# A change to a kernel

A Trainium2 kernel in raw Bass. Each change is traced through the code before it is run; then its result is given, and at the end why.

## The inputs

From the reference program:

~~~python
D_MODEL = 1024
BATCH = 1
SEQ = 256
DEPTH = 2
N_META = 16
BLOCK = 128
PAD = BLOCK - N_META
ROPE_THETA = 10000.0
NORM_EPS = 1e-6
MASK_VALUE = -1e30
MLA_HEADS = 8
MLA_Q_LORA = 256
MLA_KV_LORA = 128
MLA_NOPE = 64
MLA_ROPE = 32
MLA_V = 64
MLA_QK = MLA_NOPE + MLA_ROPE
SB_HEADS = 8
SB_HEAD_DIM = 64
DIFF_HEADS = 4
DIFF_HEAD_DIM = 64
DIFF_V_DIM = 2 * DIFF_HEAD_DIM
N_BRANCHES = 3
MLA_OUT = MLA_HEADS * MLA_V
SB_OUT = SB_HEADS * SB_HEAD_DIM
DIFF_QK = DIFF_HEADS * 2 * DIFF_HEAD_DIM
DIFF_OUT = DIFF_HEADS * DIFF_V_DIM
BRANCH_WIDTH = MLA_OUT + SB_OUT + DIFF_OUT
D_FF = 4 * D_MODEL
IN_SIZES = (MLA_Q_LORA, MLA_KV_LORA, MLA_ROPE,
            SB_OUT, SB_OUT, SB_OUT,
            DIFF_QK, DIFF_QK, DIFF_OUT,
            N_BRANCHES * D_MODEL)
IN_COLS = sum(IN_SIZES)
GRID_W = 64
CTX_LEN = 256
N_MIXERS = 4
MIX_RET, MIX_NAT, MIX_POOL, MIX_SWA = 0, 1, 2, 3
N_RET = len(range(MIX_RET, DEPTH, N_MIXERS))
N_NAT = len(range(MIX_NAT, DEPTH, N_MIXERS))
def setup_inputs(seed=0):
    out = dict(first_inputs(seed))
    for name, value in second_inputs(seed + 1).items():
        if name != "x":
            out[name + "_2"] = value
    return out
def setup_inputs(seed=0):
    import zlib
    import numpy as np
    out = dict(_drawn_inputs(seed))
    spreads = {}
    factors = {'ln1_g': 2.728,
     'mla_cq_norm_g': 8.0,
     'mla_ckv_norm_g': 8.0,
     'mla_q_norm_g': 8.0,
     'mla_k_norm_g': 8.0,
     'diff_q_norm_g': 5.307,
     'diff_k_norm_g': 5.942,
     'diff_lambda': 3.595,
     'diff_out_norm_g': 5.27,
     'gate_b': 8.0,
     'b_mod_2': 8.0,
     'norm_g_2': 8.0,
     'ret_gn_g_2': 8.0,
     'nat_rpb_2': 64.0,
     'final_norm_g_2': 8.575}
    for name, (base, spread) in spreads.items():
        noise = np.random.default_rng([zlib.crc32(name.encode()), seed]).standard_normal(out[name].shape)
        drawn = base * np.exp(spread * noise) if base else spread * noise
        out[name] = jnp.asarray(drawn.astype(out[name].dtype))
    for name, factor in factors.items():
        out[name] = (out[name] * factor).astype(out[name].dtype)
    return out
~~~

## The kernel

This version passes the check below. Parts that the changes do not touch are left out, as marked.

~~~python
from contextlib import ExitStack, contextmanager
import math
import numpy as np
import concourse.bass as bass
from concourse import mybir
F32 = mybir.dt.float32
F32R = mybir.dt.float32r
ACT = mybir.ActivationFunctionType
ALU = mybir.AluOpType
AX = mybir.AxisListType.X
P = 128
D = 1024
NC = D // P
NX, NM, NCTX = 256, 16, 256
T1 = NX + NM
# ... lines 16 to 19 left out
MH, MQK, MNOPE, MROPE, MV = 8, 96, 64, 32, 64
# ... lines 21 to 31 left out
C_ONES, C_ID, C_ROW, C_P96, C_P128, C_TRI = (P * i for i in range(6))
C_ROW2 = C_ROW + 63
C_MSK = 6 * P
# ... lines 35 to 38 left out
C_DS = C_DC + T1
C_RS = C_DS + T1
# ... lines 41 to 45 left out
PL = 52
(P_LN1, P_LN2, P_CQ, P_CKV, P_MQ, P_MK, P_DQ, P_DK, P_LAM, P_DO, P_GB) = (0, 8, 16, 18, 19, 20, 21, 22, 23, 27, 28)
# ... lines 48 to 51 left out
P_DEC = P_GN + RH * RV // P
P_FG = P_DEC + 2 * RH
P_N = P_FG + NC
QT = ((0, 128), (128, 128), (256, 16))
XP = NM + T1
XQT = tuple((NM + c0, n) for c0, n in QT)
# ... lines 58 to 69 stand in the diff
def parts(n, cuts):
    at = (0,) + cuts + (n,)
# ... lines 72 to 77 stand in the diff
NORM_PARTS = {T1: ((6, 0, 3),), T2: ((6, 0, 2), (4, 2, 2)), NX: ((6, 0, 2),)}
MOD_W = 512
MOD_LATE = 8
class Count:
    def __init__(self):
        self.static, self.reg, self.per, self.entry = 0, None, 0, 0
    def add(self, n=1):
        self.static += n
    def value(self, less=0):
        s = self.static - less
        return s if self.reg is None or not self.per else self.reg * self.per + s
# ... lines 89 to 94 left out
class Lane:
# ... lines 96 to 99 left out
    def count(self, sem):
        return self.seen.setdefault(sem.name, Count())
    def take(self, sem, n=1, lag=0):
        c = self.count(sem)
        c.add(n)
        if c.reg is not None or c.static > lag:
            self.eng.wait_ge(sem, c.value(lag))
    def settle(self, sem):
        c = self.count(sem)
        if c.reg is not None or c.static:
            self.eng.wait_ge(sem, c.value())
# ... lines 111 to 123 left out
def build_program(nc, t):
    ctx = ExitStack()
    with ctx:
        base = 16512
        place = [base]
        def sb(name, floats, dt=F32, at=None):
            if at is None:
                at = place[0]
                place[0] += 32 * -(-floats // 8)
            return nc.alloc_sbuf_tensor_at(name, [P, floats], dt, offset=at)
        def sem(name):
            return ctx.enter_context(nc.semaphore(name))
# ... lines 136 to 142 left out
        whi = sb("whi", RAW * PW, F32R)
        modraw, modprod = sb("modraw", 2 * MOD_W), sb("modprod", MOD_W)
        sq = sb("sq", 2 * T2)
        tmp = sb("tmp", 2 * T2)
        rs = sb("rs", T2)
        con = sb("con", C_N)
        par = sb("par", P_N)
        modv = sb("modv", DEPTH * MODT * 2)
        modsum, eps = sb("modsum", 8), sb("eps", 1)
        arena0 = place[0]
        assert arena0 % 2048 == xhi_at % 2048, (arena0, xhi_at)
# ... lines 154 to 160 stand in the diff
            return nc.alloc_sbuf_tensor_at(name, [P, floats], dt, offset=arena0 + 4 * at)
        qm, km = ar("qm", 0, 8 * T1), ar("km", 8 * T1, 8 * T1)
        o = 16 * T1
        sbq, sbk, dfq, dfk = (ar(n, o + 4 * T1 * i, 4 * T1) for i, n in enumerate(("sbq", "sbk", "dfq", "dfk")))
        o += 16 * T1
        vm, vs, vd = (ar(n, o + 1536 * i, 1536) for i, n in enumerate(("vm", "vs", "vd")))
# ... lines 167 to 172 left out
        krope = ar("krope", outs1 + 2560 + 3 * T1, T1)
        dout, dsq = ar("dout", 16 * T1, 4 * T1), ar("dsq", 20 * T1, 4 * T1)
        att = ar("att", o, 2624)
# ... lines 176 to 216 left out
        ps = ctx.enter_context(nc.psum_tensor("ps", [P, 8 * 512], F32))
        def bank(b, lo=0, hi=512, p0=0, p1=P):
            return ps[p0:p1, b * 512 + lo:b * 512 + hi]
        landed = [sem(f"panel_landed{i}") for i in range(RAW)]
        mod_landed = [sem(f"mod_panel_landed{i}") for i in range(2)]
        bias_in = [sem(f"bias_landed{i}") for i in range(4)]
        bank_free = [sem(f"bank_evacuated{i}") for i in range(BANKS)]
        meta_front = sem("meta_tokens_in_front")
        par_in, more_in = sem("parameters_landed"), sem("x_second_half_landed")
        const_in, tables_in, small_in, up_in, ctx_in, rtab_in, out_in, bias_made = (
            sem(n) for n in ("constants_landed", "tables_landed", "x_landed", "mla_up_weights_landed", "context_landed", "retention_tables_landed", "output_stored", "bias_by_column_stored"))
        hi_split, lo_split, panel_done, tile_done, cond_in = (
            sem(n) for n in ("weights_hi_split", "weights_lo_split", "panel_products_done", "tile_inside_panel_done", "condition_landed"))
        eps_set, silu_c, mod2_ready, mod_step = (sem(n) for n in ("eps_set", "silu_c_ready", "gains_and_gates_ready", "modulation_steps"))
        acc_ready, sc_used, gate_ready = sem("squares_accumulated"), sem("attention_scores_masked"), sem("gates_ready")
        diag_ready, rs_spread = sem("inverse_rms_on_diagonals"), sem("inverse_rms_on_all_partitions")
        sq_ready, first_half_added, stat_done, root_done, rs_ready, nx_ready, nhi_ready, nlo_ready = (
            sem(n) for n in ("squares_ready", "first_half_of_last_residual_added", "square_sums_done", "roots_done", "inverse_rms_ready", "normed_ready", "normed_hi_ready", "normed_lo_ready"))
        part_d, part_hi, part_lo = (sem(n) for n in ("hidden_ready", "hidden_hi_ready", "hidden_lo_ready"))
# ... lines 236 to 243 stand in the diff
            sem("stick_" + n) for n in ("scores_copied", "log", "softplus", "suffix_sums", "exponent", "weights"))
        lam_prod, lam_ps, lam_e, do_sq, do_ps, do_rs, do_inv, do_b, do_out = (
            sem("diff_" + n) for n in ("lambda_products", "lambda_sums", "lambda_exps", "out_squares", "out_square_sums", "out_roots", "out_inverse_roots", "out_roots_broadcast", "out_normed"))
        dk_e, rope_ready, r_arg, r_e, r_s, r_p, r_o, r_vc, r_acc, r_sq, r_var, r_rs, r_gn = (
            sem("retention_" + n) for n in ("decay_exp", "rope", "decay_exponents", "decays", "scores", "decayed_scores", "out", "values_centred", "squares_added", "squares", "square_sums", "roots", "normed"))
        n_qk, n_s, n_mx, n_e, n_p, n_t, n_pt, n_o, n_hi, n_lo = (
            sem("neighbour_" + n) for n in ("projections_copied", "scores", "biased_and_row_maxima", "exps", "probs", "transposed", "transposed_copied", "out", "out_hi", "out_lo"))
        wide_free, bias_win = sem("wide_tiles_evacuated"), sem("bias_windowed")
        fin_ready = sem("output_chunk_ready")
# ... lines 253 to 261 left out
        def wait_tile(lane, n):
            lane.eng.wait_ge(bank_free[n % BANKS], n // BANKS + 1)
# ... lines 264 to 298 left out
        def _(pool):
            pool.memset(eps[:, :], EPS).then_inc(eps_set, 1)
# ... lines 301 to 341 left out
            for hh in range(NH):
                if hh >= 4 and hh % 2 == 0:
                    pool.wait_ge(n_mx, 4 * (hh // 2 - 1))
                for b in range(2):
                    src = t["skew"]
# ... lines 347 to 358 left out
        def _(pe):
# ... lines 360 to 488 left out
            def stats_last(T):
                sums_last(T)
                stay_busy(4, 7, 0)
                for i, c0 in enumerate(NORM_TILES[T]):
                    lane.take(diag_ready)
                    pe.matmul(bank(5 if c0 < 2 * P else 7, c0, c0 + P), ones, sq[:, i * P:(i + 1) * P], start=True, stop=True).then_inc(rs_spread, 1)
# ... lines 495 to 548 left out
            def up(x):
# ... lines 550 to 552 left out
                for i in range(2 * MH + 3):
# ... lines 554 to 561 left out
                    else:
                        c0, n = QT[i - 2 * MH]
                        last = pe.matmul(bank(b, 0, 512, 0, n), cqkv[:, 2 * T1 + c0:2 * T1 + c0 + n], wv, start=True, stop=True)
                    last.then_inc(up_done, 1)
                    if i in UP_FILL:
                        feature(T1, x, T1, 0)
            def units():
                held = []
                def filler(n):
                    if n < 8:
                        feature(T1, c0=0)
                        return
# ... lines 574 to 590 stand in the diff
                    if p1 != MNOPE:
                        perm = (C_P128 if p1 == P else C_P96) + p0
                        lane.take(u_rot, lag=2)
                        last = pe.matmul(bank(4 + u % 2, 0, T1, p0, p1), con[p0:p1, perm:perm + p1 - p0], tens[p0:p1, i * T1:(i + 1) * T1], start=True, stop=True)
                    last.then_inc(u_ps, 1)
                    if u in UNIT_FILL[1:]:
                        filler(UNIT_FILL.index(u))
                lane.settle(u_rot)
                return filler
            def scores(b, q, k, w0, p0, rows):
                def s(c0, n, k0, kn_, out0):
                    return pe.matmul(bank(b, out0, out0 + kn_, 0, n), q[p0:p0 + rows, w0 + c0:w0 + c0 + n], k[p0:p0 + rows, w0 + k0:w0 + k0 + kn_], start=True, stop=True)
# ... lines 603 to 622 left out
            def values(b, v, v0, dv, p0, pt, out0=0):
# ... lines 624 to 627 left out
                pe.matmul(out(128, 256), v[:, 512 + v0:512 + v0 + dv], att[:, pt + 256:pt + 384], start=False, stop=True).then_inc(o_ready, 1)
            pe.wait_ge(eps_set, 2)
            stay_busy(34)
            for layer in range(DEPTH):
# ... lines 632 to 644 left out
                feature(T1, plain, T1, 0)
                feature(T1, plain, T1, 0)
                low_rank_roots()
                feature(T1, plain, T1, 0)
                up(plain)
                lane.take(nhi_ready, NC)
# ... lines 651 to 657 stand in the diff
                    filler(n)
                lane.take(u_out, 6)
                def stick_scores(hh):
                    p0, w0 = 64 * (hh % 2), hh // 2 * T1
                    if hh:
                        lane.take(z_ready)
                    for c0, n, out0 in ((0, 128, 0), (128, 128, 272), (256, 16, 416)):
                        last = pe.matmul(bank(4, out0, out0 + T1 - c0, 0, n), sbk[p0:p0 + 64, w0 + c0:w0 + c0 + n], sbq[p0:p0 + 64, w0 + c0:w0 + T1], start=True, stop=True)
                    last.then_inc(s_ready, 1)
                def latent_values(c):
                    b = new_bank()
                    for rows, v0, lo, hi, pt in ((16, 1024, 0, 272, 384), (P, 0, 0, 256, 0), (P, 512, 128, 256, 256)):
                        for j in range(2):
                            v, w_ = v0 + (2 * c + j) * MV, PT + j * 656 + pt
                            last = pe.matmul(bank(b, lo, hi, 64 * j, 64 * j + 64), vm[0:rows, v:v + MV], att[0:rows, w_:w_ + hi - lo], start=(rows == 16), stop=(v0 == 512))
# ... lines 673 to 758 left out
                for hh in range(DH):
                    pe.matmul(bank(4 + hh, 0, T1), ident[0:DH, hh:hh + 1].broadcast_to([DH, P]), rs[0:DH, 0:T1], start=True, stop=True).then_inc(do_b, 1)
# ... lines 761 to 772 left out
            def block2():
# ... lines 774 to 799 left out
                for r in range(RH):
# ... lines 801 to 816 left out
                    pe.matmul(bank(7), ones, sq[:, 0:T2], start=True, stop=True).then_inc(r_var, 1)
# ... lines 818 to 888 left out
        def _(act):
            lane = Lane(act)
            def split():
# ... lines 892 to 895 left out
                act.activation(whi[:, s * PW:(s + 1) * PW], raw[:, s * PW:(s + 1) * PW], ACT.Copy).then_inc(hi_split, 1)
# ... lines 897 to 921 left out
            def squares(m, T):
                if m >= 3:
                    lane.take(acc_ready)
                act.activation(sq[:, (m % 2) * T2:(m % 2) * T2 + T] if m else tmp[:, 0:T], h[:, m * T2:m * T2 + T], ACT.Square).then_inc(sq_ready, 1)
            def squares_part(m, c0):
# ... lines 927 to 929 left out
                act.activation(sq[:, s:s + NX], h[:, m * T2 + c0:m * T2 + c0 + NX], ACT.Square).then_inc(sq_ready, 1)
            def root(T):
                lane.count(acc_ready).add()
                for b, i0, n in NORM_PARTS[T]:
                    lane.take(stat_done)
                    act.activation(sm[:, 48 + i0:48 + i0 + n], bank(b, i0 * SUM_W, (i0 + n) * SUM_W).rearrange("p (n x) -> p n x", x=SUM_W)[:, :, 0], ACT.Sqrt, bias=eps[:, 0:1], scale=1.0 / D).then_inc(root_done, 1)
            def norm(T, shifts=None, then=None, between=None):
# ... lines 937 to 940 left out
                for c in range(NC):
                    if between:
                        between(c)
                    if shifts is None:
                        lane.take(nx_ready)
                        act.activation(xhi[:, c * w:c * w + T], tmp[:, (c % 2) * T2:(c % 2) * T2 + T], ACT.Copy).then_inc(nhi_ready, 1)
# ... lines 947 to 952 left out
            def residual(K, T, norm_=None, gain=None, fold=False, dst=xhi):
                norm_ = T if norm_ is None else norm_
                for m, (ends, inside) in enumerate(residual_tiles_of(K)):
# ... lines 956 to 968 left out
                    elif norm_:
                        evacuated()
                        if gain is not None:
                            act.activation(dst[:, m * T1:m * T1 + T], h[:, m * T2:m * T2 + T], ACT.Identity, scale=par[:, gain + m:gain + m + 1]).then_inc(nhi_ready, 1)
# ... lines 973 to 979 left out
            for m in range(NC):
                if m % (NC // 2) == 0:
                    act.wait_ge(more_in if m else small_in, 16)
                act.activation(uhi[:, m * T1:(m + 1) * T1], h[:, m * T2:m * T2 + T1], ACT.Identity, scale=par[:, P_LN1 + m:P_LN1 + m + 1]).then_inc(nhi_ready, 1)
# ... lines 984 to 994 left out
            def normed_hi(c):
                lane.take(nx_ready)
                act.activation(xhi[:, c * XP + NM:(c + 1) * XP], tmp[:, (c % 2) * T2:(c % 2) * T2 + T1], ACT.Copy).then_inc(nhi_ready, 1)
            for layer in range(DEPTH):
                root(T1)
                T = width1(layer)
                first = lane.tile.static
                for i in range(NC):
# ... lines 1003 to 1006 left out
                    if i == 2:
                        for j in range(3):
                            wait_tile(lane, first + j)
                        act.activation(sq[:, 0:3 * T1], cqkv[:, :], ACT.Square).then_inc(low_sq, 1)
                    elif i == 4:
                        if layer == 0:
# ... lines 1013 to 1019 stand in the diff
                    if i % 2 == 0:
                        if i < MH:
                            act.activation(qm[0:MQK, i * T1:(i + 1) * T1], bank(b, 0, T1, 0, MQK), ACT.Copy).then_inc(bank_free[b], 1)
                        elif i < 2 * MH:
                            j = i - MH
                            act.activation(km[0:MNOPE, j * T1:(j + 1) * T1], bank(b, 0, T1, 0, MNOPE), ACT.Copy).then_inc(bank_free[b], 1)
                        else:
                            j = i - 2 * MH
                            n = QT[j][1]
                            act.activation(vm[0:n, j * 512:(j + 1) * 512], bank(b, 0, 512, 0, n), ACT.Copy).then_inc(bank_free[b], 1)
# ... lines 1030 to 1038 left out
                def filler(n):
# ... lines 1040 to 1045 left out
                    if n < 8:
                        b = lane.tile.slot(BANKS)
                        dst = (sbq, sbk)[n // 4]
                        act.activation(dst[:, (n % 4) * T1:(n % 4 + 1) * T1], bank(b, 0, T1), ACT.Copy, scale=(0.125, 1.0)[n // 4]).then_inc(bank_free[b], 1)
                        lane.tile.add()
                    else:
                        for j, (c0, m) in enumerate(QT):
                            b = lane.tile.slot(BANKS)
# ... lines 1054 to 1074 stand in the diff
                    if u in (KROPE + 1, KROPE + 2):
                        act.activation(sq[MNOPE:MQK, c0:c0 + T1], sq[MNOPE:MQK, (KROPE % 3) * T1:(KROPE % 3 + 1) * T1], ACT.Copy)
                    wait_tile(lane, made[u])
# ... lines 1078 to 1103 stand in the diff
                    act.activation(sm[:, DK + 8:DK + 16], sm[:, DK:DK + 8], ACT.Exp, scale=-1.0).then_inc(dk_e, 1)
                for n in range(len(UNIT_FILL), 15):
                    filler(n)
                def exps(at, a):
                    lane.take(sm_ready)
                    for i, (c0, n, rows) in enumerate(((0, 144, 128), (144, 272, 128), (416, 16, 16))):
                        v = att[0:rows, at + c0:at + c0 + n]
                        last = act.activation(v, v, ACT.Exp, bias=sm[0:rows, a * 3 + i:a * 3 + i + 1], accum_out=sm[0:rows, 12 + a * 3 + i:13 + a * 3 + i])
                    last.then_inc(e_ready, 1)
                gates_in = iter(GATE_ORDER)
                def gate():
# ... lines 1115 to 1119 left out
                    act.activation(tens[:, at:at + T], bank(b, 0, T), ACT.Identity, bias=par[:, g + i:g + i + 1]).then_inc(bank_free[b], 1)
                    lane.tile.add()
                def pair_hi(c):
                    b = lane.tile.slot(BANKS)
                    act.activation(ohi[:, c * T1:(c + 1) * T1], bank(b, 0, T1), ACT.Copy).then_inc(ohi_ready, 1)
                    lane.tile.add()
                def stick_pair_hi(c):
# ... lines 1127 to 1129 left out
                    act.activation(ohi[:, c * T1:c * T1 + NX], bank(b, NM, T1), ACT.Copy).then_inc(ohi_ready, 1)
# ... lines 1131 to 1133 left out
                for hh in range(MH):
# ... lines 1135 to 1140 left out
                    act.activation(att[:, pt:pt + 384], bank(6, 0, 384), ACT.Copy).then_inc(ptc_ready, 1)
# ... lines 1142 to 1145 left out
                def softplus(hh):
                    zs, ls = stick_bufs(hh)
                    lane.take(z_ready)
                    for v, w_ in zip(zs, ls):
                        act.activation(w_, v, ACT.Abs).then_inc(astep, 1)
                    lane.take(astep, 2)
                    for w_ in ls:
                        act.activation(w_, w_, ACT.Exp, scale=-1.0).then_inc(astep, 1)
# ... lines 1154 to 1166 left out
                for hh in range(SH):
# ... lines 1168 to 1170 left out
                    act.activation(zs[1], zs[1], ACT.Exp).then_inc(stick_ready, 1)
# ... lines 1172 to 1183 left out
                for hh in range(DH):
# ... lines 1185 to 1187 left out
                    act.activation(att[:, 1728:1728 + 384], bank(6, 0, 384), ACT.Copy).then_inc(ptc_ready, 1)
                    act.activation(att[0:16, 1728 + 384:1728 + 656], bank(7, 0, 272, 0, 16), ACT.Copy).then_inc(ptm_ready, 1)
# ... lines 1190 to 1194 left out
                    act.activation(dout[:, hh * T1:(hh + 1) * T1], bank(b, 0, T1), ACT.Copy).then_inc(bank_free[b], 1)
                    lane.tile.add()
                lane.take(do_ps)
                act.activation(rs[0:DH, 0:T1], bank(4, 0, T1, 0, DH), ACT.Sqrt, bias=eps[0:DH, 0:1], scale=1.0 / P).then_inc(do_rs, 1)
# ... lines 1199 to 1209 left out
                for hh in range(DH):
                    lane.take(do_out)
                    c = 8 + hh
                    act.activation(ohi[:, c * T1:(c + 1) * T1], dout[:, hh * T1:(hh + 1) * T1], ACT.Copy).then_inc(ohi_ready, 1)
                for mp, br in BRANCH_ORDER:
# ... lines 1215 to 1220 left out
                    for j in range(2):
                        m = 2 * mp + j
                        lane.take(part_d)
                        act.activation(mhi[:, m * T1:m * T1 + T], mrg[:, (mp % 2 * 2 + j) * T1:(mp % 2 * 2 + j) * T1 + T], ACT.Copy).then_inc(part_hi, 1)
                lane.count(part_lo).add(NC)
                residual(NC, T, gain=layer * PL + P_LN2, fold=True)
                def relu(i):
                    b = lane.tile.slot(BANKS)
                    v = tmp[:, (b % 2) * T2:(b % 2) * T2 + T]
                    if T == NX:
                        evacuated()
                        act.activation(v, v, ACT.Relu).then_inc(astep, 1)
                    else:
                        act.activation(v, bank(b, 0, T), ACT.Relu).then_inc(bank_free[b], 1)
                def hidden_hi(i):
                    b = lane.tile.slot(BANKS, -1)
                    lane.take(part_d)
                    act.activation(col(fhi, i, T1, T), sq[:, (b % 2) * T2:(b % 2) * T2 + T], ACT.Copy).then_inc(part_hi, 1)
                def squared(i, lag=2):
# ... lines 1240 to 1245 left out
                    act.activation(sq[:, (b % 2) * T2:(b % 2) * T2 + T], tmp[:, (b % 2) * T2:(b % 2) * T2 + T], ACT.Square).then_inc(part_d, 1)
# ... lines 1247 to 1272 left out
            def swiglu(layer, j, T):
# ... lines 1274 to 1277 left out
                def pair(i):
# ... lines 1279 to 1285 left out
                    act.activation(col(ghi, i, T2, T), sq[:, (b // 2) * T2:(b // 2) * T2 + T], ACT.Copy).then_inc(part_hi, 1)
                def pair_apart(i, split_now=True):
# ... lines 1288 to 1300 left out
                    act.activation(col(ghi, i, T2, T), w_, ACT.Copy).then_inc(part_hi, 1)
# ... lines 1302 to 1312 left out
            def block2():
# ... lines 1314 to 1318 left out
                def qk_copy(i0):
                    def body(i):
                        b = lane.tile.slot(BANKS)
                        hd, c = divmod(i, 2)
                        act.activation(qk2[:, (hd * 4 + i0 + c) * T2:(hd * 4 + i0 + c + 1) * T2], bank(b), ACT.Copy, scale=1.0 if i0 == 0 else RQK ** -0.5).then_inc(bank_free[b], 1)
# ... lines 1324 to 1329 left out
                def decay(r):
# ... lines 1331 to 1333 left out
                    act.activation(tmp[:, 0:512], rtab[:, R_G:R_G + 512], ACT.Exp, scale=sm[:, DK + 36 + r:DK + 37 + r]).then_inc(r_e, 1)
                for g in range(4):
                    for _ in range(3):
                        next_panel()
                    def evacuate():
                        for tt in range(4):
                            b = lane.tile.slot(BANKS)
                            if tt % 2 == 0:
                                dst = v2[:, g * 2048 + tt * 512:g * 2048 + (tt + 1) * 512]
                                if g == 1:
                                    act.activation(dst, bank(4 + tt), ACT.Copy).then_inc(wide_free, 1)
# ... lines 1345 to 1392 left out
                def evacuate():
                    for tt in range(4):
                        b = lane.tile.slot(BANKS)
                        if tt % 2 == 0:
                            act.activation(vn[:, tt * D:tt * D + 512], bank(b), ACT.Copy).then_inc(bank_free[b], 1)
                        lane.tile.add()
                def evacuate_wide():
                    for tt in (0, 2):
                        act.activation(vn[:, tt * D + 512:(tt + 1) * D], bank(4 + tt), ACT.Copy).then_inc(wide_free, 1)
# ... lines 1402 to 1406 left out
                def projected(i):
# ... lines 1408 to 1410 left out
                    if i % 2:
                        act.activation(kn[:, c * T2:(c + 1) * T2], bank(b), ACT.Copy).then_inc(n_qk, 1)
                    else:
                        act.activation(qn[:, c * NX:(c + 1) * NX], bank(b, 0, NX), ACT.Copy, scale=64 ** -0.5).then_inc(n_qk, 1)
                def nat_exp(g):
                    for j in range(2):
# ... lines 1417 to 1419 left out
                        act.activation(v, v, ACT.Exp, bias=sm[:, a:a + 1], scale=-1.0, accum_out=sm[:, 6 + a:7 + a]).then_inc(n_e, 1)
                def nat_hi(c):
                    act.wait_ge(n_o, 2 * c + 2)
                    act.activation(nhi[:, c * NX:(c + 1) * NX], bank(N_OUT + c % 2, 0, 256), ACT.Copy).then_inc(n_hi, 1)
# ... lines 1424 to 1429 left out
                for g in range(NH):
# ... lines 1431 to 1436 left out
                    for j in range(2):
                        act.wait_ge(n_t, 2 * g + j + 1)
                        act.activation(npt[:, j * 512:(j + 1) * 512], bank(N_TR + j), ACT.Copy).then_inc(n_pt, 1)
# ... lines 1440 to 1450 left out
        def _(dve):
            lane = Lane(dve)
            def step(ins):
                ins.then_inc(dstep, 1)
                lane.take(dstep)
# ... lines 1456 to 1485 left out
            def inverse_roots(T):
                for b, i0, n in NORM_PARTS[T]:
                    lane.count(stat_done).add()
                    lane.take(root_done)
                    dve.reciprocal(sm[:, 52 + i0:52 + i0 + n], sm[:, 48 + i0:48 + i0 + n]).then_inc(dstep if i0 + n < len(NORM_TILES[T]) else rs_ready, 1)
                    lane.take(dstep if i0 + n < len(NORM_TILES[T]) else rs_ready)
                    for i in range(i0, i0 + n):
                        dve.tensor_scalar(sq[:, i * P:(i + 1) * P], con[:, C_ID:C_ID + P], sm[:, 52 + i:53 + i], None, ALU.mult).then_inc(diag_ready, 1)
            def fold_roots(T):
# ... lines 1495 to 1497 left out
                dve.reciprocal(sm[:, 52:52 + n], sm[:, 48:48 + n]).then_inc(rs_ready, 1)
                lane.take(rs_ready)
                for i in range(n):
                    dve.tensor_scalar(rs[:, i * P:(i + 1) * P], con[:, C_ID:C_ID + P], sm[:, 52 + i:53 + i], None, ALU.mult).then_inc(diag_ready, 1)
# ... lines 1502 to 1528 left out
            def accumulate(m, T):
# ... lines 1530 to 1532 left out
                dve.tensor_tensor(tmp[:, 0:T], tmp[:, 0:T], sq[:, (m % 2) * T2:(m % 2) * T2 + T], ALU.add).then_inc(acc_ready, 1)
                lane.count(acc_ready).add()
            mod_count = Count()
            def mod_half():
                j = mod_count.slot(4)
                half, m = j % 2, j // 2
                landed, done = lane.count(mod_landed[half]), lane.count(mod_step)
# ... lines 1540 to 1543 left out
                for s in range(2):
                    w = modraw[:, half * MOD_W:(half + 1) * MOD_W]
                    if done.reg is not None or done.static > 1:
                        dve.wait_ge(mod_step, done.value(1))
# ... lines 1548 to 1608 left out
            def decay_logs(m):
                e, q, y, lg = (sm[:, DK + 8 * i:DK + 8 * (i + 1)] for i in range(1, 5))
                if m == 0:
                    lane.take(dk_e)
                    step(dve.tensor_scalar(q, e, 2.0, None, ALU.add))
                    step(dve.reciprocal(q, q))
                    step(dve.tensor_tensor(e, e, q, ALU.mult))
                    step(dve.tensor_tensor(q, e, e, ALU.mult))
                    step(dve.memset(y, 1.0 / 17))
                elif m < 5:
                    for k in (19 - 4 * m, 17 - 4 * m):
                        step(dve.tensor_tensor(y, y, q, ALU.mult))
                        step(dve.tensor_scalar(y, y, 1.0 / k, None, ALU.add))
                elif m == 5:
# ... lines 1623 to 1632 stand in the diff
                        lane.take(sc_used)
                    last = dve.tensor_reduce(sm[0:rows, a * 3 + i:a * 3 + i + 1], att[0:rows, at + c0:at + c0 + n], AX, ALU.max, negate=True)
                last.then_inc(sm_ready, 1)
            def softmax_scales(a, n=1):
                lane.take(e_ready, n)
                step(dve.reciprocal(sm[:, 24 + 3 * a:24 + 3 * (a + n)], sm[:, 12 + 3 * a:12 + 3 * (a + n)]))
            def copy(dst, b, scale=None, p0=0, p1=P, n=T1):
                if scale is None:
                    dve.tensor_copy(dst, bank(b, 0, n, p0, p1)).then_inc(bank_free[b], 1)
                else:
                    dve.tensor_scalar(dst, bank(b, 0, n, p0, p1), scale, None, ALU.mult).then_inc(bank_free[b], 1)
            two = lambda v: v.rearrange("p (j n) -> p j n", j=2)
            TILES3 = ((0, 144, 128), (144, 272, 128), (416, 16, 16))
# ... lines 1646 to 1658 left out
            for layer in range(DEPTH):
                L = layer * PL
                def normed_x(c):
# ... lines 1662 to 1664 left out
                    dve.scalar_tensor_tensor(tmp[:, (c % 2) * T2:(c % 2) * T2 + T1], h[:, c * T2:c * T2 + T1], par[:, g:g + 1], modprod[:, 0:T1], ALU.mult, ALU.mult).then_inc(nx_ready, 1)
# ... lines 1666 to 1671 left out
                for i in range(NC):
                    def rooted():
                        b = lane.tile.slot(BANKS)
                        dst, p0, p1 = ((cqkv[:, i * T1:(i + 1) * T1], 0, P) if i < 3 else (krope[MNOPE:MQK, :], MNOPE, MQK) if i == 3
                                       else (dfq[:, (i - 4) * T1:(i - 3) * T1], 0, P))
                        dve.tensor_tensor(dst, bank(b, 0, T1, p0, p1), modprod[p0:p1, 0:T1], ALU.mult).then_inc(bank_free[b], 1)
# ... lines 1678 to 1689 left out
                    if i == 4:
# ... lines 1691 to 1693 left out
                        dve.reciprocal(rs[0:2, 0:T1], rs[0:2, 0:T1]).then_inc(low_inv, 1)
# ... lines 1695 to 1701 left out
                for i in range(2 * MH + 3):
# ... lines 1703 to 1714 left out
                    if i in UP_FILL:
# ... lines 1716 to 1718 left out
                        dve.tensor_tensor(dfk[:, j * T1:(j + 1) * T1], bank(b, 0, T1), modprod[:, 0:T1], ALU.mult).then_inc(bank_free[b], 1)
# ... lines 1720 to 1725 left out
                lp = L + P_LAM
                lam2 = par[0:64, lp:lp + 4].rearrange("p (a b) -> p a b", b=2)
                dve.tensor_tensor(sm[0:64, 40:42], lam2[:, :, 0:1].rearrange("p a b -> p (a b)"), lam2[:, :, 1:2].rearrange("p a b -> p (a b)"), ALU.mult).then_inc(lam_prod, 1)
                def filler(n):
                    lane.panel.add()
                    split()
                    if n < 8:
# ... lines 1733 to 1739 stand in the diff
                    a = u % 2
                    x = tens[p0:p1, i * T1:(i + 1) * T1]
                    cc, ss = (C_DC, C_DS) if p1 == P else (C_MC, C_MS)
                    rot = tmp[p0:p1, a * T2:a * T2 + T1]
                    dve.tensor_tensor(rot, bank(4 + a, 0, T1, p0, p1), con[p0:p1, ss:ss + T1], ALU.mult).then_inc(u_rot, 1)
                    dve.tensor_tensor(x, x, con[p0:p1, cc:cc + T1], ALU.mult).then_inc(dstep, 1)
                    lane.take(u_rot)
                    lane.take(dstep)
                    step(dve.tensor_tensor(x, x, rot, ALU.add))
# ... lines 1749 to 1756 stand in the diff
                        if u <= KROPE:
                            turned(u)
# ... lines 1759 to 1765 stand in the diff
                step(dve.memset(sm[:, 12:24], 1.0))
                def pair_lo(c):
                    b = lane.tile.slot(BANKS)
                    lane.take(ohi_ready)
                    dve.tensor_tensor(olo[:, c * T1:(c + 1) * T1], bank(b, 0, T1), ohi[:, c * T1:(c + 1) * T1].bitcast(F32), ALU.subtract).then_inc(bank_free[b], 1)
                    lane.tile.add()
# ... lines 1772 to 1780 left out
                def latent_probs(hh):
                    a = hh % 3
                    softmax_scales(a)
                    for i, (c0, n, rows) in enumerate(TILES3):
                        v = att[0:rows, a * 432 + c0:a * 432 + c0 + n]
                        last = dve.tensor_scalar(v, v, sm[0:rows, 24 + 3 * a + i:25 + 3 * a + i], None, ALU.mult)
                    last.then_inc(p_ready, 1)
# ... lines 1788 to 1801 stand in the diff
                        latent_probs(hh + 1)
                    lane.take(pt_ready)
                    if hh and hh % 2 == 0:
                        lane.take(o_ready)
                    pt = PT + (hh % 2) * 656
                    dve.tensor_copy(att[0:16, pt + 384:pt + 656], bank(7, 0, 272, 0, 16)).then_inc(ptm_ready, 1)
# ... lines 1808 to 1814 left out
                    dve.tensor_tensor(zs[1], bank(4, 416, 432, 0, 16), con[0:16, C_SBM + 416:C_SBM + 432], ALU.add).then_inc(z_ready, 1)
                def stick_soft(hh):
                    zs, ls = stick_bufs(hh)
                    lane.take(ln_ready)
                    for v, w_ in zip(zs, ls):
                        last = dve.scalar_tensor_tensor(w_, v, 0.0, w_, ALU.max, ALU.add)
# ... lines 1821 to 1827 stand in the diff
                stick_soft(0)
                latent_lo(MH // 2 - 1)
                lane.panel.add()
                split()
                lane.tile.add()
                for hh in range(SH):
# ... lines 1834 to 1879 left out
                dve.reciprocal(rs[0:DH, 0:T1], rs[0:DH, 0:T1]).then_inc(do_inv, 1)
                for hh in range(DH):
                    v = dout[:, hh * T1:(hh + 1) * T1]
                    lane.take(do_b)
                    dve.scalar_tensor_tensor(v, v, sm[:, 45:46], bank(4 + hh, 0, T1), ALU.mult, ALU.mult).then_inc(do_out, 1)
                lane.count(part_hi).add(NC)
                def branch(mp, br):
                    def products():
# ... lines 1888 to 1900 left out
                    if br:
                        for j in range(2):
                            tens, at = gate_at(br * NC + 2 * mp + j)
                            dst = mrg[:, (mp % 2 * 2 + j) * T1:(mp % 2 * 2 + j) * T1 + T]
                            ins = dve.tensor_tensor(dst, dst, tens[:, at:at + T], ALU.add)
# ... lines 1906 to 1929 left out
                def summed(i):
                    b = lane.tile.slot(BANKS)
                    added(b, tmp[:, (b % 2) * T2:(b % 2) * T2 + T]).then_inc(bank_free[b], 1)
                summed = summed if T == NX else None
# ... lines 1934 to 2032 left out
            def block2():
# ... lines 2034 to 2052 left out
                def rope(hd):
# ... lines 2054 to 2058 left out
                    dve.tensor_tensor(t1, x2, si, ALU.mult).then_inc(dstep, 1)
                    dve.tensor_tensor(t2_, x1, si, ALU.mult).then_inc(dstep, 1)
                    lane.take(dstep, 2)
                    dve.tensor_tensor(x1, x1, co, ALU.mult).then_inc(dstep, 1)
                    dve.tensor_tensor(x2, x2, co, ALU.mult).then_inc(dstep, 1)
# ... lines 2064 to 2246 left out
    con = np.zeros((P, C_N), np.float32)
# ... lines 2248 to 2251 left out
    con[0, C_RS2], con[1, C_RS2] = 1.0 / 256, 1.0 / P
# ... lines 2253 to 2277 left out
    for d, cc, cs_, rows in ((MROPE, C_MC, C_MS, [MNOPE]), (64, C_DC, C_DS, [0, 64])):
# ... lines 2279 to 2296 left out
    c0 = np.clip(col - KW // 2, 0, GW - KW)[:, None]
# ... lines 2298 to 2336 left out
def parameters(a):
    par = np.zeros((P, P_N), np.float32)
    for l in range(DEPTH):
# ... lines 2340 to 2346 left out
        par[:, o + P_DQ] = np.tile(a["diff_q_norm_g"][l], 2)
        par[:, o + P_DK] = np.tile(a["diff_k_norm_g"][l], 2)
# ... lines 2349 to 2361 left out
    con, rt = constants()
# ... lines 2363 to 2374 left out
def kernel(**inputs):
# ... lines 2376 to 2380 left out
    t["skew"] = nc.dram_tensor("bias_by_column", (NH, 15, GW, 127), F32, kind="Internal").ap()
# ... lines 2382 to 2386 left out
~~~

## The check

Each version is built for the chip and then run in the instruction-level simulator with its race detector on. The run must end, and the outputs must be finite and agree with the reference within bounds. A version can fail by a data race, a semaphore race, a deadlock, NaN or inf, wrong values, a read of memory that it has not written, or a refusal by the build. The simulator fills memory that was never written with NaN and refuses most reads of bytes that still belong to an earlier tile. The race detector takes semaphore waits and drains, with what follows from them, as order. Queue order serves between TensorE's matmuls and transposes, except in the row-tile case below; on another engine it does not order a compute instruction's write after an earlier compute instruction's read, whatever the distance. It also counts as data races, when nothing orders them, two engines on one PSUM bank and 32-partition quadrant, reads included; two matmuls from different row tiles of one tiling mode into one bank and quadrant; and two Pool instructions in which different Q7 cores both read or both write the same 16 partitions, the cores being counted from each operand's start partition. A wait on an engine's compute instruction covers its earlier compute instructions. Most reads of SBUF or PSUM bytes last written under another tensor's name are refused, padding included.

## Change 1, to the kernel above

~~~diff
--- before.py
+++ after.py
@@ -58,12 +58,15 @@
 N_GATES_H = 6
 FIRST, LEAD = 3, 2
 UP_FILL = (3, 7, 11, 15)
-UNIT_FILL = (-1, 1, 3, 5, 7, 9, 11, 13, 15, 16, 18, 20, 22, 24)
-KROPE, UNITS = 16, 25
+UNIT_FILL = (-1, 2, 5, 8, 12, 13, 14, 16, 17, 18, 20, 21, 23, 24)
+QUERIES, KROPE, UNITS = 12, 16, 25
+Q_AT = 288
 UNIT_LAG = 2
 BRANCH_ORDER = ((0, 0), (0, 1), (1, 0), (0, 2), (1, 1), (1, 2)) + tuple((mp, br) for mp in (2, 3) for br in range(3))
 DIFF_LEAD, DIFF_FILL = 2, (1, 2, 1, 1)
 GATE_ORDER = tuple(range(2 * NC, 3 * NC)) + tuple(range(2 * NC))
+def query_roots_at(head, diff):
+    return [8 * t + head if diff else 24 + 16 * t + 2 * head for t in range(3)]
 def up_tile(i):
     return i + sum(f < i for f in UP_FILL)
 NORMED_IN_FIRST, NORMED_IN_UP = {0: 0, 1: 1, 2: 2, 3: 3, 5: 4}, {4: 5, 8: 6, 12: 7}
@@ -72,6 +75,7 @@
     return [(a, b - a) for a, b in zip(at, at[1:])]
 PT = 3 * 432
 SUM_W, DK = 64, 64
+QR = DK + 40
 N_TR, N_OUT = 2, 0
 N_PROJ, N_EARLY = 2 * NC, 4
 NORM_TILES = {T1: (0, 128, T1 - 128), T2: (0, 128, 256, 384), NX: (0, 128)}
@@ -154,7 +158,7 @@
         place[0] += 4 * AW
         steady = sb("steady", P)
         gsc = sb("gsc", DEPTH * 3 * NC * 2)
-        sm = sb("small", DK + 40)
+        sm = sb("small", DK + 40 + 72)
         assert place[0] <= 229368, place[0] - 229368
         def ar(name, at, floats, dt=F32):
             assert at + floats <= AW, (name, at + floats)
@@ -236,8 +240,8 @@
         dstep, astep = sem("dve_step"), sem("act_step")
         low_sq, low_ps, low_rs, low_inv, low_b, low_out, up_done, kr_ready = (
             sem("low_rank_" + n) for n in ("squares", "square_sums", "roots", "inverse_roots", "roots_broadcast", "normed", "up_products", "rope_key_copied"))
-        u_sq, u_x, u_ps, u_rot, u_ln, u_inv, u_out = (
-            sem("head_norm_" + n) for n in ("squares", "gained", "products", "rotation_read", "logs", "inverse_roots", "done"))
+        u_sq, u_x, u_ps, u_rot, u_rs, q_rs, q_inv, u_out = (
+            sem("head_norm_" + n) for n in ("squares", "gained", "products", "rotation_read", "key_roots", "query_roots", "query_inverse_roots", "done"))
         s_ready, sm_ready, e_ready, p_ready, pt_ready, ptc_ready, ptm_ready, o_ready, ohi_ready, olo_ready = (
             sem("attention_" + n) for n in ("scores", "row_maxima", "exps", "probs", "transposed", "transposed_copied", "meta_transposed_copied", "out", "out_hi", "out_lo"))
         z_ready, ln_ready, soft_ready, cum_ready, arg_ready, stick_ready = (
@@ -574,17 +578,22 @@
                     if n % 4 == 0:
                         held[:] = [new_bank() for _ in QT]
                     token_quarter(held, n % 4, QT if n < 12 else XQT, XP)
-                us = [(dfq, i, 0, P) for i in range(4)] + [(dfk, i, 0, P) for i in range(4)] + [(qm, i, 0, MQK) for i in range(MH)] + [(krope, 0, MNOPE, MQK)] + [(km, i, 0, MNOPE) for i in range(MH)]
+                us = ([(dfq, i, 0, P) for i in range(4)] + [(qm, i, 0, MQK) for i in range(MH)] + [(dfk, i, 0, P) for i in range(4)] + [(krope, 0, MNOPE, MQK)]
+                      + [(km, i, 0, MNOPE) for i in range(MH)])
                 lane.take(lam_prod)
-                pe.matmul(bank(7, 0, 2), con[0:64, C_ONES:C_ONES + P], sm[0:64, 40:42], start=True, stop=True).then_inc(lam_ps, 1)
+                pe.matmul(bank(6, 0, 2), con[0:64, C_ONES:C_ONES + P], sm[0:64, 40:42], start=True, stop=True).then_inc(lam_ps, 1)
                 filler(0)
                 for u, (tens, i, p0, p1) in enumerate(us):
                     lane.take(u_sq)
-                    if u != KROPE:
-                        n = u - (u > KROPE)
-                        lane.take(u_ln, lag=2)
+                    if u < QUERIES:
+                        for t, (c0, n) in enumerate(QT):
+                            z, at = (C_ROW2 + 31, Q_AT + query_roots_at(2 * i, True)[t]) if p1 == P else (C_ONES, Q_AT + query_roots_at(i, False)[t])
+                            last = pe.matmul(bank(7, at, at + 2, 0, n), sq[0:p1, (u % 3) * T1 + c0:(u % 3) * T1 + c0 + n], con[0:p1, z:z + 2], start=True, stop=True)
+                    elif u != KROPE:
+                        n = u - QUERIES - (u > KROPE)
+                        lane.take(u_rs, lag=2)
                         if n == 1:
-                            lane.take(lam_e)
+                            lane.take(q_rs)
                         for r0, r1 in ((0, 64), (64, P)) if p1 == P else ((0, MQK),):
                             last = pe.matmul(bank(6 + n % 2, 0, T1, r0, r1), con[r0:r1, C_ONES:C_ONES + r1 - r0], sq[r0:r1, (u % 3) * T1:(u % 3 + 1) * T1], start=True, stop=True)
                     lane.take(u_x)
@@ -651,7 +660,7 @@
                 lane.take(nlo_ready, NC)
                 lane.take(meta_front)
                 filler = units()
-                lane.take(u_out, 18)
+                lane.take(u_out, 6)
                 scores(4, qm, km, 0, 0, MQK)
                 scores(5, qm, km, T1, 0, MQK)
                 for n in range(len(UNIT_FILL), 16):
@@ -1013,7 +1022,6 @@
                             act.wait_ge(tables_in, 16)
                         lane.take(low_ps)
                         act.activation(rs[0:2, 0:T1], bank(4, 0, T1, 0, 2), ACT.Sqrt, bias=eps[0:2, 0:1], scale=con[0:2, C_RS2:C_RS2 + 1]).then_inc(low_rs, 1)
-                        act.preload_act_table_set("natural_log_exp_and_others")
                 for i in range(2 * MH + 3):
                     lane.take(up_done)
                     b = lane.tile.slot(BANKS)
@@ -1054,21 +1062,22 @@
                             act.activation((vs, vd)[n // 4 - 2][0:m, j * 512:(j + 1) * 512], bank(b, 0, 512, 0, m), ACT.Copy).then_inc(bank_free[b], 1)
                             lane.tile.add()
                     split()
-                made = ([first + 4 + i for i in range(4)] + [first + 8 + up_tile(f) + 1 for f in UP_FILL] + [first + 8 + up_tile(i) for i in range(MH)] + [first + 3]
+                made = ([first + 4 + i for i in range(4)] + [first + 8 + up_tile(i) for i in range(MH)] + [first + 8 + up_tile(f) + 1 for f in UP_FILL] + [first + 3]
                         + [first + 8 + up_tile(i) for i in range(MH, 2 * MH)])
                 L = layer * PL
-                src = ([(dfq, i, 0, P, L + P_DQ) for i in range(4)] + [(dfk, i, 0, P, L + P_DK) for i in range(4)] + [(qm, i, 0, MQK, L + P_MQ) for i in range(MH)]
+                src = ([(dfq, i, 0, P, L + P_DQ) for i in range(4)] + [(qm, i, 0, MQK, L + P_MQ) for i in range(MH)] + [(dfk, i, 0, P, L + P_DK) for i in range(4)]
                        + [(krope, 0, MNOPE, MQK, L + P_MK)] + [(km, i, 0, MNOPE, L + P_MK) for i in range(MH)])
-                def summed(v):
-                    n = v - (v > KROPE)
-                    rows, scale, c = (P, 1.0 if v < 4 else 1.0 / 64, C_RS + 1) if v < 8 else (MQK, 1.0 if v < KROPE else 1.0 / MQK, C_RS)
-                    inverse = (rs, modprod)[n % 2][0:rows, 0:T1]
+                def key_root(v):
+                    n = v - QUERIES - (v > KROPE)
+                    rows, width = (P, 64) if v < KROPE else (MQK, MQK)
                     if n == 1:
-                        wait_tile(lane, made[7])
+                        wait_tile(lane, made[KROPE - 1])
                     lane.take(u_out, lag=2)
-                    bias = con[0:rows, c:c + 1] if v < 4 or 8 <= v < KROPE else eps[0:rows, 0:1]
-                    act.activation(inverse, bank(6 + n % 2, 0, T1, 0, rows), ACT.Ln, bias=bias, scale=scale).then_inc(u_ln, 1)
-                    return inverse
+                    act.activation((rs, modprod)[n % 2][0:rows, 0:T1], bank(6 + n % 2, 0, T1, 0, rows), ACT.Sqrt, bias=eps[0:rows, 0:1], scale=1.0 / width).then_inc(u_rs, 1)
+                def query_roots():
+                    for c0, n, rows, c in ((0, 16, P, C_RS + 1), (16, 8, 16, C_RS + 1), (24, 32, P, C_RS), (56, 16, 16, C_RS)):
+                        last = act.activation(sm[0:rows, QR + c0:QR + c0 + n], bank(7, Q_AT + c0, Q_AT + c0 + n, 0, rows), ACT.Sqrt, bias=con[0:rows, c:c + 1])
+                    last.then_inc(q_rs, 1)
                 def squares_of(u):
                     tens, i, p0, p1, g = src[u]
                     c0 = (u % 3) * T1
@@ -1078,26 +1087,27 @@
                     act.activation(sq[p0:p1, c0:c0 + T1], tens[p0:p1, i * T1:(i + 1) * T1], ACT.Square).then_inc(u_sq, 1)
                 squares_of(0)
                 lane.take(lam_ps)
-                act.activation(sm[:, 42:44], bank(7, 0, 2), ACT.Exp).then_inc(lam_e, 1)
+                act.activation(sm[:, 42:44], bank(6, 0, 2), ACT.Copy).then_inc(astep, 1)
+                lane.take(astep)
                 for u in range(UNITS + 2):
                     if u < UNITS:
                         lane.take(u_sq)
-                    inverse = None
                     if u >= 2:
                         lane.take(u_ps)
-                        if u - 2 != KROPE:
-                            inverse = summed(u - 2)
+                        if u - 2 == QUERIES - 1:
+                            query_roots()
+                        elif u - 2 >= QUERIES and u - 2 != KROPE:
+                            key_root(u - 2)
                     if u + 1 < UNITS:
                         squares_of(u + 1)
                     if u < UNITS:
                         tens, i, p0, p1, g = src[u]
                         x = tens[p0:p1, i * T1:(i + 1) * T1]
                         act.activation(x, x, ACT.Identity, scale=par[p0:p1, g:g + 1]).then_inc(u_x, 1)
-                    if inverse is not None:
-                        lane.take(u_ln)
-                        act.activation(inverse, inverse, ACT.Exp, scale=-0.5).then_inc(u_inv, 1)
                     if u - UNIT_LAG in UNIT_FILL:
                         filler(UNIT_FILL.index(u - UNIT_LAG))
+                act.preload_act_table_set("natural_log_exp_and_others")
+                act.activation(sm[:, 42:44], sm[:, 42:44], ACT.Exp).then_inc(lam_e, 1)
                 if layer == 0:
                     act.activation(sm[:, DK:DK + 8], par[:, P_DEC:P_DEC + 2 * RH], ACT.Abs).then_inc(astep, 1)
                     lane.take(astep)
@@ -1623,10 +1633,13 @@
                     step(dve.tensor_tensor(y, y, e, ALU.mult))
                     step(dve.tensor_scalar(lg, par[:, P_DEC:P_DEC + 2 * RH], 0.0, None, ALU.min))
                     step(dve.scalar_tensor_tensor(lg, y, -2.0, lg, ALU.mult, ALU.add))
-            def softmax_masked(b, at, a):
+            def softmax_masked(b, at, a, head, diff=False):
                 lane.take(s_ready)
-                dve.tensor_tensor(att[:, at:at + 416], bank(b, 0, 416), con[:, C_MSK:C_MSK + 416], ALU.add).then_inc(dstep, 1)
-                dve.tensor_tensor(att[0:16, at + 416:at + 432], bank(b, 416, 432, 0, 16), con[0:16, C_MSK + 416:C_MSK + 432], ALU.add).then_inc(sc_used, 1)
+                for (c0, n, rows), q, done in zip(TILES3, query_roots_at(head, diff), (None, dstep, sc_used)):
+                    masked = dve.scalar_tensor_tensor(att[0:rows, at + c0:at + c0 + n], bank(b, c0, c0 + n, 0, rows), sm[0:rows, QR + q:QR + q + 1], con[0:rows, C_MSK + c0:C_MSK + c0 + n],
+                                                      ALU.mult, ALU.add)
+                    if done:
+                        masked.then_inc(done, 1)
                 lane.take(dstep)
                 for i, (c0, n, rows) in enumerate(TILES3):
                     if i == 2:
@@ -1733,7 +1746,7 @@
                         lane.tile.add()
                     elif n % 4 == 3:
                         lane.tile.add(len(QT))
-                src = ([(dfq, i, 0, P) for i in range(4)] + [(dfk, i, 0, P) for i in range(4)] + [(qm, i, 0, MQK) for i in range(MH)] + [(krope, 0, MNOPE, MQK)]
+                src = ([(dfq, i, 0, P) for i in range(4)] + [(qm, i, 0, MQK) for i in range(MH)] + [(dfk, i, 0, P) for i in range(4)] + [(krope, 0, MNOPE, MQK)]
                        + [(km, i, 0, MQK) for i in range(MH)])
                 def turned(u):
                     tens, i, p0, p1 = src[u]
@@ -1749,8 +1762,10 @@
                 def normed(v):
                     tens, i, p0, p1 = src[v]
                     x = tens[0:p1, i * T1:(i + 1) * T1]
-                    lane.take(u_inv)
-                    dve.tensor_tensor(x, x, (rs, modprod)[(v - (v > KROPE)) % 2][0:p1, 0:T1], ALU.mult).then_inc(u_out, 1)
+                    root = (rs, modprod)[(v - QUERIES - (v > KROPE)) % 2][0:p1, 0:T1]
+                    lane.take(u_rs)
+                    step(dve.reciprocal(root, root))
+                    dve.tensor_tensor(x, x, root, ALU.mult).then_inc(u_out, 1)
                 for u in range(UNITS + 2):
                     if u < UNITS:
                         lane.take(u_ps)
@@ -1759,7 +1774,14 @@
                     if u == KROPE:
                         dve.tensor_copy(km[MNOPE:MQK, :].rearrange("p (h n) -> p h n", h=MH), krope[MNOPE:MQK, :].unsqueeze(1).broadcast_to([MROPE, MH, T1])).then_inc(kr_ready, 1)
                         lane.take(kr_ready)
-                    if u >= 2 and u - 2 != KROPE:
+                    if u - 2 == QUERIES - 1:
+                        lane.take(q_rs)
+                        dve.reciprocal(sm[:, QR:QR + 16], sm[:, QR:QR + 16])
+                        dve.reciprocal(sm[0:16, QR + 16:QR + 24], sm[0:16, QR + 16:QR + 24])
+                        dve.reciprocal(sm[:, QR + 24:QR + 56], sm[:, QR + 24:QR + 56])
+                        dve.reciprocal(sm[0:16, QR + 56:QR + 72], sm[0:16, QR + 56:QR + 72]).then_inc(q_inv, 1)
+                        lane.take(q_inv)
+                    elif u - 2 >= QUERIES and u - 2 != KROPE:
                         normed(u - 2)
                     if u - UNIT_LAG in UNIT_FILL:
                         filler(UNIT_FILL.index(u - UNIT_LAG))
@@ -1788,14 +1810,14 @@
                 def latent_lo(c):
                     lane.tile.add(2)
                     pair_lo(c)
-                softmax_masked(4, 0, 0)
-                softmax_masked(5, 432, 1)
+                softmax_masked(4, 0, 0, 0)
+                softmax_masked(5, 432, 1, 1)
                 filler(14)
                 latent_probs(0)
                 filler(15)
                 for hh in range(MH):
                     if 0 < hh < MH - 1:
-                        softmax_masked(4 + (hh + 1) % 2, (hh + 1) % 3 * 432, (hh + 1) % 3)
+                        softmax_masked(4 + (hh + 1) % 2, (hh + 1) % 3 * 432, (hh + 1) % 3, hh + 1)
                     if hh >= 3 and hh % 2:
                         latent_lo(hh // 2 - 1)
                     if hh + 1 < MH:
@@ -1821,7 +1843,7 @@
                     last.then_inc(soft_ready, 1)
                 def diff_masked(hh):
                     for a in range(2):
-                        softmax_masked(4 + a, (hh % 2) * 864 + a * 432, (hh % 2) * 2 + a)
+                        softmax_masked(4 + a, (hh % 2) * 864 + a * 432, (hh % 2) * 2 + a, 2 * hh + a, True)
                 lane.count(o_ready).add(1 + SH // 2 + DH)
                 stick_masked(0)
                 stick_masked(1)
~~~

### Trace

1. The hunks, in order.
 - Constants: `UNIT_FILL` gets new positions, and `QUERIES = 12`, `Q_AT = 288` and `query_roots_at` are new.
 - `QR = DK + 40` is new, and `sm` grows by 72 floats.
 - Semaphores: `u_ln, u_inv` go; `u_rs, q_rs, q_inv` come.
 - PE: the units are reordered dfq, qm, dfk, krope, km; the lambda sum moves to bank 6; query square sums become two-column matmuls into bank 7; `take(u_out, 18)` becomes 6.
 - ACT: the preload moves, `key_root`/`query_roots` use Sqrt, and the lambda Exp comes after the loop.
 - DVE: `softmax_masked` scales by a column of `sm`; `normed` covers keys only and takes the reciprocal itself; four reciprocals invert the query roots.

2. Column map. For diff pair i, `query_roots_at(2*i, True)` gives 8t+2i, two columns wide. For i=0..3 and t=0..2 this covers 0..23, tile 2 at 16..23. For latent head i the base is 24+16t+2i: 24..55 for t=0,1 and 56..71 for t=2. Both copies hold the same all-ones sum. The ACT groups (0,16,P), (16,8,16), (24,32,P), (56,16,16) and the four reciprocals match these ranges and rows. Rows 16 and up of the t=2 columns are never written, and `sm[0:rows, ...]` reads 16 rows there. No unwritten byte is read. Bank 7 ends at column 360, and `sm` at DK+40+72.

3. Values. Squares are taken before gain and rotation, as before, and a factor per query commutes with both and with the score product. The score tiles have query rows 128, 128, 16, the QT order. The biases `C_RS+1` and `C_RS` with scale 1 are those of the old query branch, so the softmax scale stays inside the root. Latent calls pass heads 0, 1, then hh+1 = 2..7; diff passes 2*hh+a, matching halves 0:64 and 64:128. The moving columns `C_ROW2 + 31` and +32 must be ones on one half each; the `C_ROW` contents are left out. No visible line contradicts them. The mask is added after the scale, as before.

4. Can bank 7 be overwritten or collide? Units 0..11 write columns 288..359, each start/stop on its own, so cleared bits harm nothing. ACT reads at its iteration 13 after `lane.take(u_ps)` for unit 11. PE writes bank 6 at u=12 (n=0), and at u=13 (n=1) bank 7 only after `lane.take(q_rs)`. That closes it. Earlier DVE readers of bank 7 lie before `lam_prod`, which PE takes first.

5. Bank 6 holds lambda until ACT copies it. The removed `take(lam_e)` guarded this at n==1. Now PE's first key write, u=12, waits `u_sq` of unit 12, issued by ACT after `lane.take(astep)` on the copy. The copy is complete by then. The later Exp in place reads `sm[:, 42:44]` after that same wait. DVE's consumer of `lam_e` is not printed, but the whole DVE stretch from `lam_prod` through the unit loop is printed and contains no such wait, so the late Exp cannot block that loop.

6. Key roots. On PE, `take(u_rs, lag=2)` at n=2 waits for 1, so key_root 0 has read bank 6. On ACT, `take(u_out, lag=2)` at n=2 waits for 1, so DVE has finished with `rs`. At n==1 `made[KROPE-1]` = made[15] is the last UP_FILL tile, the last reader of `modprod`. In layer 1 the counts stand at 12, so n=0 waits for 11 and n=1 for 12. Each layer adds 4+8 = 12 on every side.

7. DVE `normed`: it takes `u_rs`, then `step(reciprocal)` waits on dstep before the multiply. The Trainium skill says the VectorE drain does not make a same-engine read after write safe; here the semaphore does. The query reciprocals are disjoint, and `take(q_inv)` covers all four, as ACT's `q_rs` covers its four writes.

8. `u_out`: units 12..15 give 4, then km 0 and 1 at v=17,18 give 6, exactly what scores 0 and 1 need. The old 24-18 left six for later heads, and 12-6 leaves six. qm rotations precede these on DVE, each with a step wait.

9. Does the denser `UNIT_FILL` deadlock? DVE runs filler k at iteration u_k+2 and, where that iteration is below `UNITS`, needs `u_ps` of that iteration first. The old 15, 16 put PE filler 9 before DVE could run filler 8, so PE depends at most on the filler two back. New tight cases: 12,13,14 gives filler 6 at u=14 and DVE filler 4 at iteration 14, whose `u_ps` PE increments before its filler. 16,17,18 is the same, filler 9 against 7. Fillers 7 (16 against 15), 8 (17 against 16), 10 (20 against 19), 11 (21 against 20), 12 (23 against 22) and 13 (24 against 23) hold too. DVE iteration 14 also needs key_root 12 from ACT iteration 14, which needs only `u_ps` 12. The split internals are left out.

10. Banks in the fillers, taking four in the ring, though `BANKS` itself is not printed. Filler 8 at u=17 needs tiles 4, 5, 6 freed by ACT iterations 14, 15, 16. Filler 12 at u=23 needs tiles 8, 9 freed by ACT filler 11 at iteration 23, which needs `u_ps` 21 and no later filler. It advances.

11. `sq` has three slots: ACT writes unit u+1 at iteration u after `u_ps` of u-2. The query matmuls precede the rotation matmul that increments `u_ps`, so they are covered. `KROPE` stays at 16, so the slot arithmetic for the rope rows is unchanged. `made`, `src` on ACT, `src` on DVE and `us` have one order.

12. `softmax_masked`: one PSUM input, an SBUF input and an SBUF [rows,1] scalar, all from partition 0, which is legal. Increments go to none, dstep, sc_used; `take(dstep)` covers tile 0 as well, and tile 2 waits `sc_used`. `TILES3` is bound before any call.

13. Build and tables. `sm` gains 288 bytes; the total against 229368 cannot be formed. One semaphore is added net. Sqrt now runs without the preload, which is placed after the last Sqrt and before the Exp.

14. No fault follows from the printed lines. The riskiest access is bank 7's reuse by key n=1, closed by `lane.take(q_rs)`. What remains is the unseen `C_ROW` columns, the space assert and the panel lead. The forecast is a pass.

Verdict before the run: it passes the check (chance of passing: 80 in 100).

### Result

The version passed the check. It also gave the right result on a Trainium2 chip.

## Why change 1 passed

A near version failed with a data race:

~~~text
PsumBankConflict: PSUM bank conflict (core 0): PE WRITE(ps) and the earlier Activation READ(ps) both use PSUM bank 7, partitions 0-31, and nothing orders them: the earlier instruction is Activation instruction #93 and engine PE is only synchronized with Activation instructions through #89.
Prior Instruction I-13966 : ACT Activation out=[dt.float32@small_66_set+160:[[176, 16], [1, 16]]] in=[dt.float32@ps_set+3928:[[4096, 16], [1, 16]], dt.float32@con_59_set+2944:[[2947, 16], [1, 1]], 1, 0] func=ActivationFunctionType.Sqrt  update:S[head_norm_query_roots]++1
[cut]
~~~

From that version to this one (the hunks that bear on the fault; 5 others are left out):

~~~diff
--- before.py
+++ after.py
@@ -591,4 +593,6 @@
                         n = u - QUERIES - (u > KROPE)
                         lane.take(u_rs, lag=2)
+                        if n == 1:
+                            lane.take(q_rs)
                         for r0, r1 in ((0, 64), (64, P)) if p1 == P else ((0, MQK),):
                             last = pe.matmul(bank(6 + n % 2, 0, T1, r0, r1), con[r0:r1, C_ONES:C_ONES + r1 - r0], sq[r0:r1, (u % 3) * T1:(u % 3 + 1) * T1], start=True, stop=True)
~~~

The easiest place to break is PSUM bank 7. Query sums fill its columns 288 to 359, ACT reads them in `query_roots`, and the second key unit (u=13, n=1) then writes `bank(6 + n % 2, ...)`, which is bank 7 too. `lane.take(u_rs, lag=2)` does not help at n=1: in layer 0 it waits for nothing. The `u_sq` of unit 13 comes from ACT iteration 12, one before `query_roots`. Only `if n == 1:` / `lane.take(q_rs)` orders the write.

The near version lacks that line. Its message names ACT #93, a Sqrt updating `head_norm_query_roots`. Its output `small`+160 is DK+40+56 and its input `ps`+3928 is 7*512+288+56, so it is the fourth query Sqrt: 16 columns, 16 partitions. PE was synchronized only through #89. The message cuts off the PE instruction; likely it is the n=1 key sum. The columns do not overlap (the key sum writes 0 to 271, the query sums 288 to 359), but bank and quadrant alone decide: that rule is in the message and on the PSUM skill page, which also gives `PSUM_COLLISION` on silicon. The near version on a chip: not run.

The wait cannot close a cycle: `query_roots` needs nothing from PE later than the `u_ps` of unit 11, which PE has issued before u=13.

The trace in hindsight. Step 4 decided it: it named bank 7's reuse at u=13 and closed it with `lane.take(q_rs)`, the very line whose absence failed. The recounts hold: columns 0 to 71, ACT iteration 13 for unit 11, 12 `u_out` per layer, 6 after km 0 and 1, and the filler pairs of step 9. Steps 9 and 10 rest on left-out split internals and an assumed `BANKS` of four; step 3 rests on unprinted `C_ROW` contents. The pass, on the chip too, settles those doubts and the space assert of step 13 for this version. Step 9 left unexamined whether the new `q_rs` wait could itself deadlock.

To carry over. When a change parks small sums in a PSUM bank and quadrant that a later matmul reuses, check that a wait of the matmul's engine covers the last reader, whatever columns each uses; a lagged wait may be empty on the first trips.
